# A change to a kernel

A Trainium2 kernel in raw Bass for eight cores. Each change is traced through the code before it is run; then its result is given, and at the end why.

## The inputs

From the reference program:

~~~python
D_MODEL = 1024
BATCH = 8
SEQ = 8192
DEPTH = 1
N_META = 16
BLOCK = 128
PAD = BLOCK - N_META
HG_HEADS = 4
HG_K = 128
HG_V = 128
HG_KW = HG_HEADS * HG_K
HG_VW = HG_HEADS * HG_V
SUB = 16
ATT_HEADS = 8
ATT_KV_HEADS = 2
HEAD_DIM = 64
ATT_QW = ATT_HEADS * HEAD_DIM
ATT_KVW = ATT_KV_HEADS * HEAD_DIM
WINDOW = 128
ROPE_THETA = 10000.0
N_BRANCH = 2
D_FF = ((-(-8 * D_MODEL // 3) + 255) // 256) * 256
EPS = 1e-5
ALPHA = (2.0 * DEPTH) ** 0.25
BETA = (8.0 * DEPTH) ** -0.25
SPLIT_SIZES = (HG_KW, HG_KW, HG_VW, HG_VW, ATT_QW, ATT_KVW, ATT_KVW, N_BRANCH * D_MODEL)
IN_W = sum(SPLIT_SIZES)
kernel_name = "hgrn2_swa_sink_hybrid_deepnorm"
def setup_inputs(seed: int = 0) -> dict:
    key = jax.random.key(seed)
    ks = jax.random.split(key, 18)
    f32 = jnp.float32
    nrm = lambda k, shape, s: jax.random.normal(k, shape, f32) * s
    return {
        "x": nrm(ks[0], (BATCH, SEQ, D_MODEL), 1.0),
        "meta_tokens": nrm(ks[1], (N_META, D_MODEL), 1.0),
        "ln_emb_g": 1.0 + nrm(ks[2], (D_MODEL,), 0.02),
        "ln_emb_b": nrm(ks[3], (D_MODEL,), 0.02),
        "w_in": nrm(ks[4], (DEPTH, D_MODEL, IN_W), D_MODEL ** -0.5),
        "hg_lower_bounds": nrm(ks[5], (DEPTH + 1, HG_KW), 0.1),
        "hg_norm_g": 1.0 + nrm(ks[6], (DEPTH, HG_V), 0.02),
        "attn_sinks": nrm(ks[7], (DEPTH, ATT_HEADS), 0.5),
        "w_branch_hg": nrm(ks[8], (DEPTH, HG_VW, D_MODEL), HG_VW ** -0.5),
        "w_branch_attn": nrm(ks[9], (DEPTH, ATT_QW, D_MODEL), ATT_QW ** -0.5),
        "w_out": nrm(ks[10], (DEPTH, D_MODEL, D_MODEL), BETA * D_MODEL ** -0.5),
        "ln1_g": 1.0 + nrm(ks[11], (DEPTH, D_MODEL), 0.02),
        "ln1_b": nrm(ks[12], (DEPTH, D_MODEL), 0.02),
        "w_ffn_in": nrm(ks[13], (DEPTH, D_MODEL, 2 * D_FF), D_MODEL ** -0.5),
        "w_ffn_out": nrm(ks[14], (DEPTH, D_FF, D_MODEL), BETA * D_FF ** -0.5),
        "ln2_g": 1.0 + nrm(ks[15], (DEPTH, D_MODEL), 0.02),
        "ln2_b": nrm(ks[16], (DEPTH, D_MODEL), 0.02),
    }
~~~

## The kernel

This version passes the check below. Parts that the changes do not touch are left out, as marked.

~~~python
import math
import numpy as np
import concourse.bass as bass
import concourse.mybir as mybir
from concourse.bass_utils import run_bass_kernel_spmd
F32 = mybir.dt.float32
BF16 = mybir.dt.bfloat16
U32 = mybir.dt.uint32
AF = mybir.ActivationFunctionType
ALU = mybir.AluOpType
D = 1024
SEQ = 8192
NTILES = SEQ // 128 + 1
N_META = 16
# ... lines 15 to 22 left out
NT = SEQ // 128
NG = NT // 4
# ... lines 25 to 35 left out
class Sems:
    def __init__(self, nc):
        s = nc.alloc_semaphore
        self.tr, self.mp, self.qf, self.s1 = s("pe_tr"), s("pe_meta"), s("pe_qf"), s("pe_s1")
        self.fa, self.v, self.hg = s("pe_fa"), s("pe_v"), s("pe_hg")
        self.fx, self.fy, self.pv = s("pe_fx"), s("pe_fy"), s("pe_pv")
        self.fo, self.fst = s("pe_fo"), s("pe_fst")
        self.gk, self.br, self.s5 = s("pe_gate"), s("pe_branch"), s("pe_wout")
# ... lines 44 to 56 left out
        self.ss, self.og, self.ao = s("dve_ss"), s("dve_og"), s("dve_ao")
# ... lines 58 to 69 left out
        self.hT = [s("d_hT%d" % i) for i in range(4)]
# ... lines 71 to 73 left out
        self.ogT, self.wq, self.rt = s("d_ogT"), s("d_wq"), s("d_rt")
        self.wg = [s("d_wg%d" % i) for i in range(2)]
        self.wb = [s("d_wb%d" % i) for i in range(2)]
        self.wst, self.rs = s("d_wst"), [s("d_rs%d" % i) for i in range(2)]
# ... lines 78 to 85 stand in the diff
        self.h1s = [s("d_h1s%d" % i) for i in range(3)]
        self.hA = [s("d_hA%d" % i) for i in range(4)]
# ... lines 88 to 106 left out
def build():
# ... lines 108 to 113 left out
    meta = din("meta", [N_META, D])
# ... lines 115 to 134 left out
    amask = din("amask", [128, 128], U32)
# ... lines 136 to 139 left out
    wgb_d = dint("wgb_bf", [8, 128, 3072], BF16)
# ... lines 141 to 166 left out
    qd = sb.many("qd", [128, 4, 4, 128], BF16, 2)
    kd = sb.many("kd", [128, 4, 4, 128], BF16, 2)
    am = sb("am", [128, 128], U32)
# ... lines 170 to 192 left out
    wq = sb("wq", [128, 2048], BF16)
    hT = sb.many("hT", [128, 8, 512], BF16, 3)
    ogT = sb.many("ogT", [128, 4, 512], BF16, 2)
    aoT = sb.many("aoT", [128, 4, 512], BF16, 2)
    wg = sb.many("wg", [128, 2048], BF16, 2)
    wb = sb.many("wb", [128, 1024], BF16, 2)
# ... lines 199 to 204 left out
    flat = lambda t: t[:].rearrange("p a b -> p (a b)")
    x0 = [xA[0][:], xA[1][:], flat(ogT[1]).bitcast(F32), flat(aoT[1]).bitcast(F32)]
# ... lines 207 to 212 stand in the diff
    h1b = sb.many("h1b", [128, D], BF16, 8)
    hA = sb.many("hA", [128, 8, 512], BF16, 2)
# ... lines 215 to 225 left out
    ps = nc.alloc_psum_tensor("ps", [128, 8, 512], F32)
    bank = lambda p, k: ps[:, 2 * p + k, :]
    pair = lambda p: ps[:, 2 * p:2 * p + 2, :].rearrange("p a b -> p (a b)")
    S = Sems(nc)
# ... lines 230 to 239 left out
    n_ln1 = lambda p: N_LN1 + p + 1
# ... lines 241 to 243 left out
    wide = [flat(hT[k]).bitcast(F32) for k in (1, 2)]
    mixb = [xB[:], flat(ogT[0]).bitcast(F32), flat(aoT[0]).bitcast(F32), wide[0][:, 0:D], wide[0][:, D:2 * D],
# ... lines 246 to 251 left out
    def tensor(e):
        def mm8(o, left, right):
            for c in range(8):
                i = e.matmul(o, left(c), right(c), start=(c == 0), stop=(c == 7))
            return i
# ... lines 257 to 270 left out
        def meta_kv():
            wait_cast(C_AKV, C_AKV + 1)
            e.wait_ge(S.tm0, 16)
            mm8(ps[M0:M1, 7, 0:256], lambda c: hTm[:, c, :], lambda c: wakv[:, c, :]).then_inc(S.mp, 1)
        def meta_f(h):
# ... lines 276 to 279 left out
            mm8(ps[:, 6, 16 * h:16 * h + 16], lambda c: w[:, c * 256 + 128:c * 256 + 256], lambda c: hTm[:, c, :]).then_inc(S.mp, 1)
        def meta_state():
            wait_cast(C_V, C_V + 1)
            e.wait_ge(S.mD, 3)
            mm8(ps[M0:M1, 7, :], lambda c: hTm[:, c, :], lambda c: wv[:, c, :]).then_inc(S.mp, 1)
# ... lines 285 to 290 left out
        def qf(g, h):
# ... lines 292 to 294 left out
            else:
                e.wait_ge(S.wq, 16 * (4 * (g - 1) + h + 1))
            if h == 0:
                if g < 2:
                    e.wait_ge(S.htc, 4 * g + 4)
                else:
                    for s in range(4):
                        e.wait_ge(S.hT[s], 16 * (g - 1))
# ... lines 303 to 305 left out
            i.then_inc(S.qf, 1)
        def s1(t):
# ... lines 308 to 312 left out
            mm8(bank(p_s1(t), 1)[:, 0:256], hTs, lambda c: wakv[:, c, :]).then_inc(S.s1, 1)
        def vhg(t):
# ... lines 315 to 318 left out
            mm8(bank(P_VHG[s], 0), hTs, lambda c: wv[:, c, :]).then_inc(S.v, 1)
            mm8(bank(P_VHG[s], 1), hTs, lambda c: whg[:, c, :]).then_inc(S.hg, 1)
# ... lines 321 to 328 left out
        def fo(t):
# ... lines 330 to 341 left out
            i.then_inc(S.fo, 1)
        def fst(t):
# ... lines 344 to 347 left out
            i.then_inc(S.fst, 1)
        def scores(t, which, sem):
# ... lines 350 to 364 left out
            i.then_inc(sem, 1)
        def fx(t):
            e.wait_ge(S.qkT[t % 2], 16 * ((t + 1) // 2))
            if t > 1:
                e.wait_ge(S.ao, t - 1)
# ... lines 370 to 377 left out
        def pv(t):
# ... lines 379 to 382 left out
            if t == 1:
                e.wait_ge(S.sl, 32)
# ... lines 385 to 396 left out
        def gate(g, c, p):
            e.wait_ge(S.wg[c % 2], 16 * ((8 * g + c) // 2 + 1))
            w = wg[c % 2]
            for k in range(2):
                mm8(bank(p, k), lambda q: w[:, q * 256 + k * 128:q * 256 + (k + 1) * 128],
                    lambda q: hT[g % 3][:, q, :]).then_inc(S.gk, 1)
        def branch(g, c, p):
            e.wait_ge(S.wb[c % 2], 16 * ((8 * g + c) // 2 + 1))
            if c == 0:
                e.wait_ge(S.ogT, 16 * (4 * g + 4))
                e.wait_ge(S.ao, 4 * g + 4)
            for k, of in ((0, ogT), (1, aoT)):
                for h in range(4):
                    a = k * 512 + h * 128
                    i = e.matmul(bank(p, k), wb[c % 2][:, a:a + 128], of[g % 2][:, h, :], start=(h == 0), stop=(h == 3))
            i.then_inc(S.br, 1)
# ... lines 413 to 486 left out
        for G in range(1, NG):
# ... lines 488 to 558 left out
            gate(g, 6, P_G[6])
            gate_read(g, 5)
            if nxt:
                qf(G + 1, 2)
            pv(t)
            gate_read(g, 6)
            branch(g, 5, P_B[5])
            if nxt:
                qf_read(G + 1, 2)
            branch(g, 6, P_B[6])
            branch_read(g, 5)
            gate(g, 7, P_G[7])
# ... lines 571 to 574 left out
            branch(g, 7, P_B[7])
# ... lines 576 to 584 left out
            fo(t)
            fst(t)
# ... lines 587 to 589 left out
            if nxt:
                qf(G + 1, 3)
# ... lines 592 to 595 left out
                qf_read(G + 1, 3)
                s1(t + 4)
# ... lines 598 to 636 stand in the diff
        s5(t + 1, 1)
        gate_read(g, 7)
# ... lines 639 to 649 left out
        for E in range(NE):
            for s in range(4):
                e.wait_ge(S.hA[s], 32 * (E + 1))
            for j in range(NJ):
# ... lines 654 to 661 left out
                elif E > 0:
# ... lines 663 to 695 left out
    def scalar(e):
        act = e.activation
        v3 = lambda a: a.rearrange("p (c t) -> p c t", c=8)
        def cast_h(t):
# ... lines 700 to 702 left out
            elif t > 10:
                g, s = gs(t - 2)
                e.wait_ge(S.hT[s], 16 * (g - 1))
# ... lines 706 to 712 left out
        def copy_hT(t):
            g, s = gs(t)
            e.wait_ge(S.tr, t)
            e.copy(out=hT[g][:, :, s * 128:(s + 1) * 128], in_=v3(pair(2))).then_inc(S.htc, 1)
        def ex(t):
            a = 256 if t == 1 else 0
            e.wait_ge(S.fx, t)
            if t == 2:
                e.wait_ge(S.sl, 32)
# ... lines 722 to 731 left out
        def vb_thg(t):
            s = gs(t)[1]
            e.wait_ge(S.v, t)
            if t > 2:
                e.wait_ge(S.fst, t - 2)
            elif t == 2:
                e.wait_ge(S.mp, 7)
            e.copy(out=vb[t % 2][:], in_=bank(P_VHG[s], 0)).then_inc(S.vb, 1)
# ... lines 740 to 742 left out
            act(out=thg[:], in_=bank(P_VHG[s], 1), func=AF.Tanh, scale=0.5).then_inc(S.thg, 1)
        def squares(t):
            e.wait_ge(S.fo, t)
            if t > 1:
                e.wait_ge(S.ogT, 16 * (t - 1))
            for h in range(4):
                sl = slice(h * 128, (h + 1) * 128)
                i = act(out=og[:, sl], in_=ps[:, 7, sl], func=AF.Square, accum_out=ss[t % 2][:, h:h + 1])
            i.then_inc(S.sq, 1)
        def state(t):
            if t <= NT:
                e.wait_ge(S.tm, t)
                if t > 2:
                    e.wait_ge(S.fo, t - 2)
                e.copy(out=Rbf[t % 2][:], in_=Tst[:]).then_inc(S.rbf, 1)
        def gate(g, c, p):
            if 8 * g + c > 1:
                e.wait_ge(S.m12, 8 * g + c - 1)
            else:
                e.wait_ge(S.htc, 8)
            for k in range(2):
                e.wait_ge(S.gk, 2 * (8 * g + c) + k + 1)
                act(out=half(thG[c % 2], k), in_=bank(p, k), func=AF.Tanh, scale=0.5).then_inc(S.gt, 1)
        def mix(t, p):
# ... lines 767 to 772 left out
            if t == NT - 6:
                e.wait_ge(S.br, 8 * (NG - 1))
                e.wait_ge(S.gk, 16 * (NG - 1))
            if t == NT:
                e.wait_ge(S.mt, 8 * NG)
# ... lines 778 to 782 left out
        def tanh_qf(g, h):
            n = 4 * g + h
            e.wait_ge(S.qf, n + 1)
# ... lines 786 to 799 left out
        def denominators(t):
            e.wait_ge(S.pv, t)
            if t > 1:
                e.wait_ge(S.ao, t - 1)
# ... lines 804 to 832 left out
        for k in (0, 2):
# ... lines 834 to 853 left out
            if k == 0:
                e.wait_ge(S.snk, 32)
                for p in (64, 96):
                    act(out=snk[p:p + 1, :], in_=snk[p:p + 1, :], func=AF.Exp).then_inc(S.aset, 1)
# ... lines 858 to 861 left out
                for i in range(2):
                    e.copy(out=erow(EY[i], 96), in_=snk[96:97, :]).then_inc(S.aset, 1)
                e.copy(out=erow(EX[0], 64), in_=snk[64:65, :]).then_inc(S.aset, 1)
# ... lines 865 to 880 left out
        def first_h1(p):
            e.wait_ge(S.hn, n_ln1(p))
            if p == 0:
                e.wait_ge(S.dd, NT)
                e.wait_ge(S.s1, NT)
            e.copy(out=h1b[turn[p]][:], in_=h1[p % 3][:]).then_inc(S.h1b, 1)
        for G in range(NG):
            g = G - 1
            gates, nxt, norm = G > 0, G + 1 < NG, G + 2 < NG
            for s in range(4):
# ... lines 891 to 896 left out
                if gates:
                    if s == 3:
                        mix(t - 7, P_S5[0])
                    else:
                        c = (0, 3, 5)[s]
                        gate(g, c, P_G[c])
                squares(t)
                state(t + 1)
                if gates and s < 3:
                    c = (1, 4, 6)[s]
                    gate(g, c, P_G[c])
                if norm:
                    if s == 3:
# ... lines 910 to 917 stand in the diff
                if nxt:
# ... lines 919 to 931 left out
                if gates and s in (0, 2):
                    c = 2 if s == 0 else 7
# ... lines 934 to 945 stand in the diff
        def silu_c(J):
# ... lines 947 to 952 left out
        def cast_h1(E, p):
            k = turn[p % 8]
            e.wait_ge(S.hn, n_ln1(p))
            e.wait_ge(S.hA[k % 4], 32 * (E + 1))
            e.copy(out=h1b[k][:], in_=h1[p % 3][:]).then_inc(S.h1b, 1)
        e.preload_act_table_set(SET_S)
        e.wait_ge(S.og, NT)
        e.wait_ge(S.fst, NT)
        e.wait_ge(S.ta, NT)
        for E in range(NE):
# ... lines 963 to 985 left out
    def vector(e):
# ... lines 987 to 998 left out
        def ln_centre(n, b, G, r=slice(0, 128)):
            k = n % 2
            stt(out=b[r, :], in0=b[r, :], scalar=mv[k][r, 0:1], in1=G[r, :], op0=ALU.subtract, op1=ALU.mult).then_inc(S.dl, 1)
        def ln_scale(n, b, B, r=slice(0, 128)):
            k = n % 2
            e.wait_ge(S.pw, n)
            e.wait_ge(S.dl, 3 * n)
            stt(out=b[r, :], in0=b[r, :], scalar=rs[k][r, 0:1], in1=B[r, :], op0=ALU.mult, op1=ALU.add).then_inc(S.hn, 1)
# ... lines 1007 to 1012 left out
        def ln0_a(t):
            if t == 1:
                e.wait_ge(S.gemb, 32)
            ln0_stats(t)
            ln_centre(n_ln(t), x0[x_buf(t)[0]], Gemb)
        def ln0_b(t):
            ln_scale(n_ln(t), x0[x_buf(t)[0]], Bemb)
        def ln1_a(p):
            if p == 0:
# ... lines 1022 to 1027 stand in the diff
            A11, A12, A21, A22 = hA[0][:, 0:4, sl], hA[0][:, 4:8, sl], hA[1][:, 0:4, sl], hA[1][:, 4:8, sl]
            tt(out=sA[0][:, :, sl], in0=A11, in1=A22, op=ALU.add)
            tt(out=sA[1][:, :, sl], in0=A21, in1=A11, op=ALU.subtract)
            tt(out=sA[2][:, :, sl], in0=A11, in1=A12, op=ALU.add)
            tt(out=sA[3][:, :, sl], in0=A21, in1=A22, op=ALU.add)
            tt(out=sA[4][:, :, sl], in0=A12, in1=A22, op=ALU.subtract).then_inc(S.su, 1)
# ... lines 1034 to 1040 stand in the diff
                e.wait_ge(S.fo, t - 2)
            e.copy_predicated(out=A_sb[t % 2][:], mask=am[:].unsqueeze(1).to_broadcast([128, 4, 128]),
                              data=ps[:, 6, :].rearrange("p (h t) -> p h t", h=4)).then_inc(S.ap, 1)
        def swish(t):
# ... lines 1045 to 1047 left out
            stt(out=gn2[:], in0=thg[:], scalar=1.0, in1=bank(P_VHG[gs(t)[1]], 1), op0=ALU.add,
# ... lines 1049 to 1061 left out
        def add_state(t):
            T = Tst[:].rearrange("p h v -> p (h v)")
            e.wait_ge(S.fst, t)
# ... lines 1065 to 1071 left out
        def norm_o(t):
# ... lines 1073 to 1075 left out
            for h in range(4):
                sl = slice(h * 128, (h + 1) * 128)
                i = stt(out=og[:, sl], in0=ps[:, 7, sl], scalar=rsn[i2][:, h:h + 1], in1=gn2[:, sl], op0=ALU.mult,
                        op1=ALU.mult)
            i.then_inc(S.og, 1)
        def q_swish(g, h):
            q2 = th[h % 2][:, 0:512]
            e.wait_ge(S.th, 4 * g + h + 1)
            stt(out=q2, in0=q2, scalar=1.0, in1=bank(P_QF[h], 0), op0=ALU.add, op1=ALU.mult).then_inc(S.q2, 1)
# ... lines 1085 to 1088 left out
        def k_decay(g, h):
            e.wait_ge(S.ei, 4 * g + h + 1)
            if g > 1 and h == 0:
                e.wait_ge(S.fo, 4 * (g - 1))
                e.wait_ge(S.fst, 4 * (g - 1))
# ... lines 1094 to 1103 left out
        def attend(t):
# ... lines 1105 to 1109 left out
            if g > 1 and s == 0:
                e.wait_ge(S.br, 8 * (g - 1))
            tt(out=aoT[g % 2][:, :, s * 128:(s + 1) * 128].rearrange("p j (h q) -> p h j q", q=64),
               in0=ps[:, 4, :].rearrange("p (h j q) -> p h j q", h=2, j=4),
               in1=rd[:].rearrange("p (h j q) -> p h j q", h=2, j=4), op=ALU.mult).then_inc(S.ao, 1)
# ... lines 1115 to 1131 left out
        def merge(g, c, p):
            n = 8 * g + c
            e.wait_ge(S.gt, 2 * n + 2)
            e.wait_ge(S.br, n + 1)
            if n > 0:
                e.wait_ge(S.mt, n)
                if c == 0 and 0 < g < NG - 1:
# ... lines 1139 to 1158 left out
        ln0_a(1)
        ln0_b(1)
        e.wait_ge(S.meta, 32)
        ln_stats(2, xB, Gemb, meta_rows)
        ln_centre(2, xB, Gemb, meta_rows)
        e.wait_ge(S.hgc, 16)
        ts(out=lbw[:, 8:9], in0=lbw[:, 8:9], scalar1=0.5, scalar2=None, op0=ALU.mult).then_inc(S.dset, 1)
        tt(out=cC2[:], in0=lbw[:, 0:4], in1=lbw[:, 4:8], op=ALU.subtract).then_inc(S.dset, 1)
        ln_scale(2, xB, Bemb, meta_rows)
        ln0_a(2)
        e.wait_ge(S.aset, 1)
# ... lines 1170 to 1226 left out
        tt(out=slo, in0=snk[64:65, :], in1=slo, op=ALU.subtract).then_inc(S.dset, 1)
# ... lines 1228 to 1247 left out
        for G in range(NG):
            g = G - 1
            gates, nxt, norm = G > 0, G + 1 < NG, G + 2 < NG
            for s in range(4):
                t = 4 * G + s + 1
                if gates and s == 3:
                    merge(g, 7, P_B[7])
                mask_A(t)
# ... lines 1256 to 1263 stand in the diff
                decay_state(t + 1)
# ... lines 1265 to 1277 stand in the diff
                    merge(g, (0, 3, 5)[s], P_B[(0, 3, 5)[s]])
                if nxt:
                    scan(G + 1, s)
                attend(t)
# ... lines 1282 to 1291 stand in the diff
                        q_decay(G + 1, s)
                        rope(t + 4)
                    else:
                        rope(t + 4)
                        q_decay(G + 1, s)
# ... lines 1297 to 1302 stand in the diff
                    e.wait_ge(S.fo, NT)
                    e.wait_ge(S.wso[0], 16 * (NU // 2))
                    e.wait_ge(S.wso[1], 16 * (NU // 2))
                    e.wait_ge(S.qkT[0], 16 * (NT // 2))
# ... lines 1307 to 1316 stand in the diff
            stt(out=z[:], in0=z[:], scalar=mv[k][:, 0:1], in1=G2[:], op0=ALU.subtract, op1=ALU.mult).then_inc(S.dl2, 1)
        def ln2_s(i):
# ... lines 1319 to 1322 left out
        for E in range(NE):
            for j in range(NJ):
                J = NJ * E + j
                a, b = tA[J % 2], tB[J % 2]
# ... lines 1327 to 1333 stand in the diff
                e.wait_ge(S.pr, 7 * J + 4)
                e.wait_ge(S.pb, J + 1)
# ... lines 1336 to 1352 left out
                if part == 0:
                    ln1_a(p)
                elif part == 1:
                    ln1_c(p)
                elif part == 2:
                    ln1_s(p)
            if E + 1 < NE:
                p = 8 * E + 14
                ln1_a(p)
                ln1_c(p)
                ln1_s(p)
# ... lines 1364 to 1393 left out
    def gpsimd(e):
        tt = e.tensor_tensor
        def power(n):
            e.wait_ge(S.ve, n)
            if n == 1:
                e.wait_ge(S.dset, 1)
            tt(out=rs[n % 2][:], in0=rs[n % 2][:], in1=cneg[:, 0:1], op=ALU.pow).then_inc(S.pw, 1)
# ... lines 1401 to 1410 left out
        def scale_branch(h):
            e.wait_ge(S.xbh, 16 * (h + 1))
            if h == 0:
                e.wait_ge(S.dset, 4)
                e.wait_ge(S.qf, 4)
# ... lines 1416 to 1419 left out
        def select(E, h, p1, older, sem):
# ... lines 1421 to 1424 left out
            if sem is not None:
                i.then_inc(sem, 1)
# ... lines 1427 to 1467 left out
        def add_mix(p):
            t = tile1(p)
            e.wait_ge(S.hl[p % 3], 16 * (p // 3 + 1))
            if p % 8 == 0:
                for k in range(2):
                    e.wait_ge(S.rs[k], 8 * (p + 8))
            e.dma_start(out=h1[p % 3][:], in_=rows(r_d, t), accum_op=ALU.add).then_inc(S.ha[p % 3], 16)
# ... lines 1475 to 1483 left out
        e.wait_ge(S.gemb, 32)
# ... lines 1485 to 1488 left out
        power(2)
        power(3)
        cast_qf(1)
        power(4)
        cast_qf(2)
        power(5)
# ... lines 1495 to 1501 left out
        power(6)
        cast(C_V, flat(wv), w_v)
        power(7)
# ... lines 1505 to 1510 left out
        power(8)
        rotate(4)
        power(9)
        affine(7)
        affine(8)
        for G in range(NG):
            g = G - 1
            gates, nxt, norm = G > 0, G + 1 < NG, G + 2 < NG
            for s in range(4):
# ... lines 1520 to 1522 left out
                if nxt and not norm and s == 3:
                    for p in range(3):
                        add_mix(p)
                mask_x(t)
                mask_y(t)
                if gates and s == 1:
# ... lines 1529 to 1539 stand in the diff
                    for k in ((0,), (1, 2))[s % 2]:
                        cast_ffn(u // 4, k)
# ... lines 1542 to 1557 left out
                elif G == 1 and s < 3:
                    for k in range(4 * s - 4, 4 * s):
                        cast(C_O + k, wo[:, k, :], w_o[:, k * 1024:(k + 1) * 1024])
# ... lines 1561 to 1578 stand in the diff
            tt(out=gT[J % NJ][:, 512:1024], in0=tC[J % 2][:], in1=tB[J % 2][:], op=ALU.mult).then_inc(S.g2, 1)
        def power2(i):
# ... lines 1581 to 1583 left out
        e.wait_ge(S.ogT, 16 * NT)
        e.wait_ge(S.pv, NT)
        for E in range(NE):
            for j in range(NJ):
# ... lines 1588 to 1596 left out
                elif E > 0:
                    power2(8 * E - 1)
                p, part = step(E, j - 1)
                if part == 0:
                    power(n_ln1(p))
                if E + 1 < NE and j in (9, 12, 15, 18, 21):
                    add_mix(8 * E + 11 + (j - 9) // 3)
            gated(J)
            if E + 1 < NE:
                power(n_ln1(8 * E + 14))
            for i8 in range(8):
# ... lines 1608 to 1610 left out
                if E + 1 < NE and i8 == 0:
                    power(n_ln1(8 * E + 15))
                if E + 2 < NE and 3 < i8 < 7:
                    add_mix(8 * (E + 2) + i8 - 4)
    def sync(e):
        load = lambda o, i, sem: e.dma_start(out=o, in_=i).then_inc(sem, 16)
        turned = lambda o, i, sem: e.dma_start_transpose(out=o, in_=i).then_inc(sem, 16)
# ... lines 1618 to 1653 left out
        def turn_k(t):
            g, s = gs(t)
            e.wait_ge(S.dd, 4 * g + 4)
            if t > 2:
                e.wait_ge(S.fst, t - 2)
            elif t == 2:
                e.wait_ge(S.mp, 7)
            turned(ktok[t % 2][:], kd[g % 2][:, s, :, :].rearrange("p h t -> p (h t)"), S.kt[t % 2])
        def turn_og(t):
# ... lines 1663 to 1667 left out
            if g > 1 and s == 0:
                e.wait_ge(S.br, 8 * (g - 1))
            turned(ogT[g % 2][:, :, s * 128:(s + 1) * 128], og[:], S.ogT)
        def turn_h(t):
            g, s = gs(t)
            e.wait_ge(S.hbf, t)
            if g > 2:
                e.wait_ge(S.gk, 16 * (g - 2))
            turned(hT[g % 3][:, :, s * 128:(s + 1) * 128], hbf[t % 2][:], S.hT[s])
        def load_wq(n):
            g, h = n // 4 + 1, n % 4
            if g < NG:
                e.wait_ge(S.qf, 4 * g + h)
                if n == 0:
                    e.wait_ge(S.qs, 64)
                load(wq[:], wqf_d[h], S.wq)
        def load_wg(n):
            if n < 8 * NG:
                if n < 8:
                    wait_cast(C_G + 3 * (n % 8), C_G + 3 * (n % 8) + 3)
                if n > 1:
                    e.wait_ge(S.gk, 2 * n - 2)
                else:
                    e.wait_ge(S.qf, 4)
                    e.wait_ge(S.qs, 64)
                load(wg[n % 2][:], wgb_d[n % 8, :, 0:2048], S.wg[n % 2])
        def load_wb(n):
            if n < 8 * NG:
                if n < 8:
                    wait_cast(C_G + 3 * (n % 8), C_G + 3 * (n % 8) + 3)
                if n > 1:
                    e.wait_ge(S.br, n - 1)
# ... lines 1700 to 1705 stand in the diff
        def load_wst(u):
            if u < NU:
                if u > 0:
                    e.wait_ge(S.ws, u)
                load(wst[:].rearrange("p b n -> p (b n)"), w_fi[u // 4, :, u % 4, :], S.wst)
        def store_wso(u):
            if 0 <= u < NU:
                e.wait_ge(S.ws, u + 1)
                load(wfi_d[u // 4, :, u % 4, 0:640], wso[u % 2][:].rearrange("p b n -> p (b n)"), S.wso[u % 2])
        def store_branch(h):
            for cc in range(4):
                c = 4 * h + cc
                load(wgb_d[c, :, 2048:2560].rearrange("p (h n) -> p h n", h=4),
                     mT[:, 4 * h:4 * h + 4, cc * 128:(cc + 1) * 128], S.wbs)
        def load_branch(h):
            e.wait_ge(S.bsc, 2 * h) if h else e.wait_ge(S.mA, 1)
            load(xB[:], w_bh[h], S.xbh)
        def load_h(p):
            if p < 8 * NE:
                if p > 2:
                    e.wait_ge(S.h1s[p % 3], 16 * (p // 3))
                    e.wait_ge(S.h1b, p - 2)
                else:
                    if p == 0:
                        e.wait_ge(S.hbf, NT)
                        for k in range(4):
                            e.wait_ge(S.hs[k], 16 * max(x_buf(t)[1] for t in range(1, NT + 1) if x_buf(t)[0] == k))
                            e.wait_ge(S.hT[k], 16 * (NG - 2))
                load(h1[p % 3][:], rows(h_d, tile1(p)), S.hl[p % 3])
        def store_h1(p):
            e.wait_ge(S.hn, n_ln1(p))
            load(rows(h_d, tile1(p)), h1[p % 3][:], S.h1s[p % 3])
        def turn_h1(p):
            E, k = p // 8, turn[p % 8]
            e.wait_ge(S.h1b, p + 1)
            if p == 0:
                e.wait_ge(S.s1, NT)
                e.wait_ge(S.dd, NT)
                e.wait_ge(S.qk, NT)
                for i in range(2):
                    e.wait_ge(S.qkT[i], 16 * (NT // 2))
            elif p % 8 == 0:
                e.wait_ge(S.pr, 7 * NJ * E)
                e.wait_ge(S.su, 4 * E)
            turned(hA[k // 4][:, :, (k % 4) * 128:(k % 4 + 1) * 128], h1b[k][:], S.hA[k % 4])
        def load_wr(J):
            if J < NJ * NE:
                if J > 2:
                    e.wait_ge(S.pr, 7 * (J - 2))
                for a in range(2):
                    q = (2 * J + a) % 6
                    load(wr[q][:].rearrange("p c m n -> p (c m n)"),
                         wfi_d[J % NJ, :, 2 * a:2 * a + 2, :].rearrange("p c n -> p (c n)"), S.wr[q])
        def load_hr(i):
# ... lines 1760 to 1763 left out
            load(hr[i % 3][:], rows(h_d, i + 1), S.hr[i % 3])
        def store_out(i):
            e.wait_ge(S.hn2, i + 1)
            load(rows(out, i), zb[i % 2][:], S.o[i % 2])
        load_x(1)
        load(Gemb[:], bc(ln_emb_g), S.gemb)
        load(Bemb[:], bc(ln_emb_b), S.gemb)
        load_x(2)
        load(xB[M0:M1, :], meta, S.meta)
        load(rt[M0:M1, :], rope_t[PAD:128, :], S.meta)
# ... lines 1774 to 1780 stand in the diff
        e.wait_ge(S.mA, 1)
        turned(hTm[:], hm[M0:M1, :], S.tm0)
# ... lines 1783 to 1791 left out
        load(wqf_d[0], wq[:], S.qs)
# ... lines 1793 to 1795 left out
        for h in range(1, 4):
            wait_cast(C_QF[h], C_QF[h] + 1)
            load(wqf_d[h], wq0[h] if h == 3 else wq0[h][:], S.qs)
# ... lines 1799 to 1813 left out
        for i in range(2):
            load(EY[i][97:98, :, :], EX[0][64:65, :, :], S.sl)
# ... lines 1816 to 1818 left out
        for G in range(NG):
            g = G - 1
            gates, nxt, norm = G > 0, G + 1 < NG, G + 2 < NG
            n = 8 * g
            for s in range(4):
# ... lines 1824 to 1827 left out
                if G == 1 and s == 0:
                    load_wb(0)
                if gates and s == 0 and G > 1:
                    store_mix(t - 5)
                if gates and s == 1:
                    load_wg(n + 4)
                if gates and s == 3:
# ... lines 1835 to 1843 stand in the diff
                if gates and s == 3:
                    load_wb(n + 9)
                if gates and s == 1:
                    load_wb(n + 4)
# ... lines 1848 to 1850 left out
                if gates:
                    if s == 3:
                        store_mix(t - 7)
                    else:
                        load_wg(n + (2, 5, 7)[s])
                if s < 3:
                    load_x(t + 9)
                if gates and s < 3:
                    load_wg(n + (3, 6, 8)[s])
                if G == 1 and s == 0:
                    load_wb(1)
# ... lines 1862 to 1866 left out
                    turn_k(t + 1)
# ... lines 1868 to 1875 stand in the diff
                    load_wq(4 * G + 1)
                    load_wb(2)
                    load_wb(3)
                if G == 0 and s == 0:
                    load_branch(2)
                elif G == 0 and s == 1:
                    load_wg(0)
                elif G == 0 and s == 2:
                    load_wg(1)
# ... lines 1885 to 1894 left out
                if gates and s < 3 and not (G == 1 and s == 0):
                    load_wb(n + (2, 5, 7)[s])
                    load_wb(n + (3, 6, 8)[s])
                if gates and s == 3:
                    store_mix(t - 5)
                if G == 0 and s > 1:
                    e.wait_ge(S.bsc, 8)
# ... lines 1902 to 1913 stand in the diff
                    load(B1[:], bc(ln1_b), S.gb)
                if G == NG - 2 and s == 1:
                    for p in range(3):
# ... lines 1917 to 1928 stand in the diff
        e.wait_ge(S.tm, NT)
        e.wait_ge(S.ap, NT)
# ... lines 1931 to 1948 stand in the diff
            done = []
            for j in range(NJ + 2):
                J = NJ * E + j
                if 0 < j <= NJ:
                    load_wr(J + 2)
                if E > 0 and j == 2:
                    store_out(8 * E - 1)
                if E == 0:
                    if j == 0:
# ... lines 1958 to 1960 left out
                        e.wait_ge(S.mt, 8 * NG)
                    if 0 < j <= NJ // 2:
                        for k in range(2 * j - 2, 2 * j):
                            load(wfo[:, k, :], wfo_d[k], S.wfo)
                    if j == 13:
                        load(G2[:], bc(ln2_g), S.gb)
                        load(B2[:], bc(ln2_b), S.gb)
# ... lines 1968 to 1970 left out
                if part == 2:
                    store_h1(p)
                p, part = step(E, j - 2)
                if part == 2:
                    load_h(p + 3)
            if E + 1 < NE:
                for p in range(8 * E + 8, 8 * E + 14):
                    turn_h1(p)
                store_h1(8 * E + 14)
                turn_h1(8 * E + 14)
                load_h(8 * E + 17)
# ... lines 1982 to 1999 left out
def _const_tables():
# ... lines 2001 to 2008 left out
    amask = (s[:, None] <= s[None, :]).astype(np.uint32)
    return rope_t, amask
def _in_maps(inputs, cores):
    rope_t, amask = _const_tables()
# ... lines 2013 to 2031 left out
    lb = np.asarray(inputs["hg_lower_bounds"], dtype=np.float32)
# ... lines 2033 to 2061 left out
~~~

## The check

Each version is built for the chip and then run in the instruction-level simulator with its race detector on. The run must end, and the outputs must be finite and agree with the reference within bounds. A version can fail by a data race, a semaphore race, a deadlock, NaN or inf, wrong values, a read of memory that it has not written, or a refusal by the build. The simulator fills memory that was never written with NaN and refuses most reads of bytes that still belong to an earlier tile.

## Change 1, to the kernel above

~~~diff
--- before.py
+++ after.py
@@ -78,8 +78,9 @@
         self.wso = [s("d_wso%d" % i) for i in range(2)]
         self.cv = [s("d_cv%d" % i) for i in range(4)]
         self.qs, self.xbh, self.wbs = s("d_qs"), s("d_xbh"), s("d_wbs")
-        self.gemb, self.meta, self.hgc = s("d_gemb"), s("d_meta"), s("d_hgc")
-        self.am, self.snk, self.sl = s("d_am"), s("d_snk"), s("d_sl")
+        self.gemb, self.meta, self.hgc = s("d_gemb"), s("d_meta"), s("d_hgc_am")
+        self.snk, self.sl = s("d_snk"), s("d_sl")
+        self.lg, self.lb = s("d_last_gate"), s("d_last_branch")
         self.tm0 = s("d_meta_transposes")
         self.hl = [s("d_hl%d" % i) for i in range(3)]
         self.ha = [s("d_ha%d" % i) for i in range(3)]
@@ -207,6 +208,9 @@
     ident, hm = thG[0][:, 0:128], thG[1]
     snk, kdm = m12, A_sb[0]
     wq0 = [wq, wg[0], wg[1], flat(mT)[:, 0:2048]]
+    wgl = [wg[0][:], wg[1][:], wq[:], kd[0][:].rearrange("p a b c -> p (a b c)"), wg[0][:], wg[1][:], wq[:], wg[0][:]]
+    qd0 = qd[0][:].rearrange("p a b c -> p (a b c)")
+    wbl = [wb[0][:], wb[1][:], qd0[:, 0:1024], qd0[:, 1024:2048], wb[0][:], wb[1][:], wb[0][:], wb[1][:]]
     sb = Place(nc, shared_end)
     G1, B1 = sb("G1", [128, D], F32), sb("B1", [128, D], F32)
     h1 = sb.many("h1", [128, D], F32, 3)
@@ -598,39 +602,59 @@
             s5_read(t - 5)
             s5(t - 4, P_S5[3])
         g, t = NG - 1, 4 * NG - 3
+        def last_gate(c, p):
+            sem, n = ((S.wg[0], 4 * g + 1), (S.wg[1], 4 * g + 1), (S.wq, 4 * g + 1), (S.lg, 1), (S.wg[0], 4 * g + 2),
+                      (S.wg[1], 4 * g + 2), (S.wq, 4 * g + 2), (S.wg[0], 4 * g + 3))[c]
+            e.wait_ge(sem, 16 * n)
+            w = wgl[c]
+            for k in range(2):
+                mm8(bank(p, k), lambda q: w[:, q * 256 + k * 128:q * 256 + (k + 1) * 128],
+                    lambda q: hT[g % 3][:, q, :]).then_inc(S.gk, 1)
+        def last_branch(c, p):
+            sem, n = ((S.wb[0], 4 * g + 1), (S.wb[1], 4 * g + 1), (S.lb, 2), (S.lb, 2), (S.wb[0], 4 * g + 2),
+                      (S.wb[1], 4 * g + 2), (S.wb[0], 4 * g + 3), (S.wb[1], 4 * g + 3))[c]
+            e.wait_ge(sem, 16 * n)
+            if c == 0:
+                e.wait_ge(S.ogT, 16 * (4 * g + 4))
+                e.wait_ge(S.ao, 4 * g + 4)
+            for k, of in ((0, ogT), (1, aoT)):
+                for h in range(4):
+                    a = k * 512 + h * 128
+                    i = e.matmul(bank(p, k), wbl[c][:, a:a + 128], of[g % 2][:, h, :], start=(h == 0), stop=(h == 3))
+            i.then_inc(S.br, 1)
         s5_read(t - 4)
-        gate(g, 0, 0)
+        last_gate(0, 0)
         s5_read(t - 1)
-        gate(g, 1, 1)
+        last_gate(1, 1)
         e.wait_ge(S.ao, NT)
-        branch(g, 0, 2)
+        last_branch(0, 2)
         e.wait_ge(S.og, NT)
         e.wait_ge(S.ta, NT)
-        branch(g, 1, 3)
+        last_branch(1, 3)
         gate_read(g, 0)
-        gate(g, 2, 0)
+        last_gate(2, 0)
         gate_read(g, 1)
-        branch(g, 2, 1)
+        last_branch(2, 1)
         branch_read(g, 0)
-        gate(g, 3, 2)
+        last_gate(3, 2)
         branch_read(g, 1)
-        gate(g, 4, 3)
+        last_gate(4, 3)
         gate_read(g, 2)
-        branch(g, 3, 0)
+        last_branch(3, 0)
         branch_read(g, 2)
-        branch(g, 4, 1)
+        last_branch(4, 1)
         gate_read(g, 3)
-        gate(g, 5, 2)
+        last_gate(5, 2)
         gate_read(g, 4)
-        gate(g, 6, 3)
+        last_gate(6, 3)
         branch_read(g, 3)
-        branch(g, 5, 0)
+        last_branch(5, 0)
         branch_read(g, 4)
-        branch(g, 6, 1)
+        last_branch(6, 1)
         gate_read(g, 5)
-        gate(g, 7, 2)
+        last_gate(7, 2)
         gate_read(g, 6)
-        branch(g, 7, 3)
+        last_branch(7, 3)
         branch_read(g, 5)
         s5(t, 0)
         branch_read(g, 6)
@@ -910,8 +934,8 @@
                         cast_h(t + 7)
                 if gates and s == 3:
                     mix(t - 6, P_S5[1])
-                if not nxt:
-                    first_h1(2 * s)
+                if not nxt and s > 0:
+                    first_h1(2 * s - 2)
                 if nxt:
                     tanh_qf(G + 1, s)
                 e.preload_act_table_set(SET_L)
@@ -934,12 +958,16 @@
                     gate(g, c, P_G[c])
                     if nxt:
                         values(t + 4)
-                if not nxt:
-                    first_h1(2 * s + 1)
+                if not nxt and s > 0:
+                    first_h1(2 * s - 1)
         g = NG - 1
         mix(NT - 4, P_S5[3])
         for c in range(8):
             gate(g, c, (0, 1, 0, 2, 3, 2, 3, 2)[c])
+            if c == 0:
+                first_h1(6)
+            elif c == 3:
+                first_h1(7)
         for k in range(4):
             mix(NT - 3 + k, k)
         Q = lambda J, k: ps[:, 4 * (J % 2) + k, :]
@@ -1022,6 +1050,10 @@
                 e.wait_ge(S.gb, 32)
             e.wait_ge(S.ha[p % 3], 16 * (p // 3 + 1))
             ln_stats(n_ln1(p), h1[p % 3], G1, eps=EPS / (ALPHA * ALPHA))
+        def ln1_c(p):
+            ln_centre(n_ln1(p), h1[p % 3], G1)
+        def ln1_s(p):
+            ln_scale(n_ln1(p), h1[p % 3], B1)
         def half_sums(E, s):
             e.wait_ge(S.hA[s], 32 * (E + 1))
             sl = slice(s * 128, (s + 1) * 128)
@@ -1034,7 +1066,7 @@
         def mask_A(t):
             e.wait_ge(S.fa, t)
             if t == 1:
-                e.wait_ge(S.am, 16)
+                e.wait_ge(S.hgc, 32)
             elif t == 2:
                 e.wait_ge(S.mD, 17)
             else:
@@ -1256,8 +1288,8 @@
                 swish(t)
                 if norm:
                     ln0_stats(t + 8)
-                elif not nxt:
-                    ln1_a(2 * s)
+                elif not nxt and s > 0:
+                    ln1_a(2 * s - 1)
                 if gates and s == 1:
                     merge(g, 2, P_B[2])
                 add_state(t)
@@ -1265,13 +1297,13 @@
                 mean_o(t)
                 if norm:
                     ln_centre(n_ln(t + 8), x0[x_buf(t + 8)[0]], Gemb)
-                elif not nxt:
-                    ln_centre(n_ln1(2 * s), h1[(2 * s) % 3], G1)
+                elif not nxt and s > 0:
+                    ln1_c(2 * s - 1)
                 norm_o(t)
                 if norm:
                     ln0_b(t + 8)
-                elif not nxt:
-                    ln_scale(n_ln1(2 * s), h1[(2 * s) % 3], B1)
+                elif not nxt and s > 0:
+                    ln1_s(2 * s - 1)
                 if nxt:
                     q_swish(G + 1, s)
                 if gates and s < 3:
@@ -1282,10 +1314,9 @@
                 if gates and s < 3:
                     merge(g, (1, 4, 6)[s], P_B[(1, 4, 6)[s]])
                 if not nxt:
-                    p = 2 * s + 1
-                    ln1_a(p)
-                    ln_centre(n_ln1(p), h1[p % 3], G1)
-                    ln_scale(n_ln1(p), h1[p % 3], B1)
+                    ln1_a(2 * s)
+                    ln1_c(2 * s)
+                    ln1_s(2 * s)
                 if nxt:
                     k_decay(G + 1, s)
                     if gates and s in (0, 2):
@@ -1297,6 +1328,11 @@
         g = NG - 1
         for c in range(8):
             merge(g, c, (2, 3, 1, 0, 1, 0, 1, 3)[c])
+            if c == 1:
+                ln1_a(7)
+                ln1_c(7)
+            elif c == 2:
+                ln1_s(7)
             if c in (2, 3, 5, 6):
                 if c == 2:
                     e.wait_ge(S.hg, NT)
@@ -1307,10 +1343,6 @@
                     e.wait_ge(S.qkT[1], 16 * (NT // 2))
                 half_sums(0, (2, 3, 5, 6).index(c))
         Q = lambda J, k: ps[:, 4 * (J % 2) + k, :]
-        def ln1_c(p):
-            ln_centre(n_ln1(p), h1[p % 3], G1)
-        def ln1_s(p):
-            ln_scale(n_ln1(p), h1[p % 3], B1)
         def ln2_c(i):
             e.wait_ge(S.dl2, 3 * i + 2)
             z, k = zb[i % 2], 2 + i % 2
@@ -1327,7 +1359,7 @@
                 if E == 0 and j == 0:
                     e.wait_ge(S.ogT, 16 * NT)
                     e.wait_ge(S.pv, NT)
-                if E == 0 and j == 12:
+                if E == 0 and j == 11:
                     e.wait_ge(S.gk, 16 * NG)
                     for k in range(2):
                         e.wait_ge(S.rs[k], 8 * NT)
@@ -1529,11 +1561,11 @@
                     merge(g, 2)
                 if norm:
                     power(n_ln(t + 8))
-                elif not nxt:
-                    power(n_ln1(2 * s))
+                elif not nxt and s > 0:
+                    power(n_ln1(2 * s - 1))
                 norm_o(t)
-                if not nxt and s > 0:
-                    add_mix(2 * s + 2)
+                if not nxt and s > 1:
+                    add_mix(2 * s)
                 u = 8 * (G - 2) + 2 * s
                 if 1 < G and u < NU:
                     weight_sums(u)
@@ -1561,18 +1593,22 @@
                 if nxt:
                     rotate(t + 4)
                 else:
-                    power(n_ln1(2 * s + 1))
-                    add_mix(2 * s + 3)
+                    power(n_ln1(2 * s))
+                    if s > 0:
+                        add_mix(2 * s + 1)
         for c in range(8):
             merge(NG - 1, c)
-            if c == 3:
-                add_mix(10)
+            if c == 1:
+                power(n_ln1(7))
+            elif c in (3, 5):
+                add_mix(8 + c // 4)
+        add_mix(10)
         def gated(J):
             e.wait_ge(S.slc, J + 1)
             e.wait_ge(S.b2, J + 1)
             if J % NJ == 0 and J > 0:
                 e.wait_ge(S.out, 8 * (J // NJ))
-            if J == 12:
+            if J == 11:
                 e.wait_ge(S.gk, 16 * NG)
                 for k in range(2):
                     e.wait_ge(S.rs[k], 8 * NT)
@@ -1700,6 +1736,23 @@
                 else:
                     e.wait_ge(S.wbs, 128)
                 load(wb[n % 2][:], wgb_d[n % 8, :, 2048:3072], S.wb[n % 2])
+        def load_gate(c):
+            g = NG - 1
+            if c == 2:
+                e.wait_ge(S.qf, 4 * NG)
+            elif c == 3:
+                e.wait_ge(S.fo, 4 * g)
+                e.wait_ge(S.fst, 4 * g)
+            else:
+                e.wait_ge(S.gk, 16 * g + (2, 4, 6, 10)[c - 4])
+            load(wgl[c], wgb_d[c, :, 0:2048], (S.wq, S.lg, S.wg[0], S.wg[1], S.wq, S.wg[0])[c - 2])
+        def load_branch_last(c):
+            g = NG - 1
+            if c < 4:
+                e.wait_ge(S.fo, 4 * g)
+            else:
+                e.wait_ge(S.br, 8 * g + (1, 2, 5, 6)[c - 4])
+            load(wbl[c], wgb_d[c, :, 2048:3072], (S.lb, S.lb, S.wb[0], S.wb[1], S.wb[0], S.wb[1])[c - 2])
         def store_mix(t):
             e.wait_ge(S.mx, t)
             load(rows(r_d, t), mix_buf(t), S.rs[t % 2])
@@ -1774,7 +1827,7 @@
         load(lbw[:], hg_c, S.hgc)
         load_x(3)
         load_x(4)
-        load(am[:], amask, S.am)
+        load(am[:], amask, S.hgc)
         for p in (64, 96):
             load(snk[p:p + 1, :], sinks, S.snk)
         store_h(1)
@@ -1835,9 +1888,8 @@
                     load_wg(n + 9)
                 if t > 1:
                     copy_v(t + 1)
-                if not nxt:
-                    if s > 0:
-                        load_h(2 * s + 2)
+                if not nxt and s > 0:
+                    store_h1(2 * s - 2)
                 if norm and s == 3:
                     turn_h(t + 5)
                     turn_h(t + 6)
@@ -1868,8 +1920,9 @@
                 turn_og(t)
                 if norm:
                     store_h(t + 8)
-                elif not nxt:
-                    store_h1(2 * s)
+                elif not nxt and s > 0:
+                    store_h1(2 * s - 1)
+                    load_h(2 * s + 1)
                 if G == 0 and s < 2:
                     load_branch(2 * s + 1)
                 if G == 1 and s == 0:
@@ -1902,12 +1955,16 @@
                     store_branch(s - 2)
                 if norm and s == 3:
                     turn_h(t + 8)
-                if not nxt:
-                    load_h(2 * s + 3)
-                    store_h1(2 * s + 1)
-                    if s > 0:
-                        turn_h1(2 * s - 2)
-                        turn_h1(2 * s - 1)
+                if not nxt and s == 1:
+                    load_gate(2)
+                    load_gate(3)
+                elif not nxt and s == 2:
+                    load_branch_last(2)
+                    load_branch_last(3)
+                if not nxt and s > 0:
+                    turn_h1(2 * s - 2)
+                    load_h(2 * s + 2)
+                    turn_h1(2 * s - 1)
                 if G == NG - 2 and s == 0:
                     e.wait_ge(S.hn, N_LN1)
                     load(G1[:], bc(ln1_g), S.gb)
@@ -1917,12 +1974,20 @@
                         load_h(p)
         n = 8 * (NG - 1)
         store_mix(NT - 4)
+        store_h1(6)
+        load_gate(4)
         turn_h1(6)
-        load_wg(n + 2)
+        load_gate(5)
+        load_branch_last(4)
+        load_h(9)
+        load_branch_last(5)
+        load_gate(6)
+        store_h1(7)
         turn_h1(7)
-        load_wg(n + 3)
-        load_wb(n + 2)
-        load_wb(n + 3)
+        load_gate(7)
+        load_branch_last(6)
+        load_h(10)
+        load_branch_last(7)
         e.wait_ge(S.fo, NT)
         e.wait_ge(S.fst, NT)
         e.wait_ge(S.ao, NT)
@@ -1931,18 +1996,8 @@
         e.wait_ge(S.wso[0], 16 * (NU // 2))
         e.wait_ge(S.wso[1], 16 * (NU // 2))
         wait_cast(C_FF + 3 * NJ - 4, C_FF + 3 * NJ)
-        load_wg(n + 4)
-        load_h(10)
-        load_wr(0)
-        load_wb(n + 4)
-        load_wg(n + 5)
-        load_wb(n + 5)
-        load_wr(1)
-        load_wg(n + 6)
-        load_wb(n + 6)
-        load_wg(n + 7)
-        load_wb(n + 7)
-        load_wr(2)
+        for J in range(3):
+            load_wr(J)
         for k in range(4):
             store_mix(NT - 3 + k)
         for E in range(NE):
~~~

### Trace

1. The hunks in order.
 - `Sems`: `S.am` is removed, `S.hgc` is renamed "d_hgc_am", and `S.lg` and `S.lb` are added.
 - Buffers: `wgl` and `wbl` name `wg`, `wq`, `kd[0]`, `wb` and two halves of `qd[0]` as weights of the last group.
 - Tensor: `last_gate` and `last_branch` replace `gate` and `branch` for g = NG-1, with the same PSUM pairs.
 - Scalar: `first_h1` is shifted by one sub-step; 6 and 7 move into the tail after gates 0 and 3.
 - Vector: `ln1_c` and `ln1_s` move up, `mask_A(1)` waits `S.hgc` at 32, the ln1 steps shift, p = 7 moves between merges 1 and 2, and the `j == 12` wait becomes `j == 11`.
 - GpSimd: `power` and `add_mix` shift, and `J == 12` becomes `J == 11`.
 - Sync: `load_gate` and `load_branch_last` are new; `am` is loaded on `S.hgc`; the h1 loads, stores and turns are reordered; the tail is rewritten.

2. The merged semaphore. Sync issues `load(lbw[:], hg_c, S.hgc)`, `load_x(3)`, `load_x(4)`, `load(am[:], amask, S.hgc)`. Each `load` adds 16 on its own completion, so the total is 32. Two waits are printed: `mask_A(1)` has `e.wait_ge(S.hgc, 32)`, and the vector prologue keeps `e.wait_ge(S.hgc, 16)` right before `ts(out=lbw[:, 8:9], in0=lbw[:, 8:9], ...)` and `tt(out=cC2[:], in0=lbw[:, 0:4], ...)`. The wait at 32 is exact, because it needs both full increments.

3. Can the wait at 16 be met by anything but the `lbw` load? That needs the `am` load to be in flight before the vector engine passes the wait. Nothing between the two `load` lines waits on the vector engine's passing of it. The body of `load_x` is left out; `x0` has four entries, and tiles 3 and 4 look like the first use of entries 2 and 3, so a wait there on a later vector step is not expected. The prologue wait sits after `ln0_b(1)` and the `S.meta` wait, which the sync queue passes over freely. Thus both DMAs can be outstanding at once on `S.hgc`.

4. Does issue on one queue help? The Trainium skill's DMA page says that a DMA's increment is made of up to 16 separate engine completions, that completion is not FIFO per issuing engine, and that two DMAs in flight sharing one semaphore let a wait for the first pass on the second's early completions. So a count of 16 may be part `lbw` and part `am`, while some of `lbw` has not landed. Before the change `am` had `S.am`, and `S.hgc` at 16 had one printed source. This is a wait that different increments can meet. The read of `lbw` is then also not ordered after its load.

5. The new weight buffers with NG = 16, g = 15. Last-group loads of `wg` reach n = 121 through `load_wg(n + 9)` with n = 112. The wait for c = 0 is 4·15+1 = 61 units on `S.wg[0]`, and n = 120 is load 120//2+1 = 61, so it agrees. `S.wq` has 4·15 = 60 earlier loads, so c = 2 waits 61 and c = 6 waits 62. `S.lg` needs 1. `S.lb` gets two loads, and both c = 2 and c = 3 wait for 2, so that shared semaphore is used in full. The counts close.

6. Reuse of the old bytes. `load_gate(2)` waits `S.qf` at 64, the last reader of `wq`. `load_gate(3)` overwrites `kd[0]`: group 14 was its last owner (even), and `S.fo` and `S.fst` at 60 follow that group's work; group 15 uses `kd[1]`. `qd[0]` likewise waits `S.fo` at 60. `load_gate(4)` waits gk 242, that is, gate 0 done before `wg[0]` is rewritten; `load_gate(5)` waits 244, gate 1; `load_gate(6)` waits 246, gate 2 on `wq`; `load_gate(7)` waits 250, gate 4. The branch waits of +1, +2, +5 and +6 are branches 0, 1, 4 and 5, which last read the `wb` slots. All match.

7. Shapes. `kd[0]` per partition is 4·4·128 = 2048 BF16, equal to a `wg` slot. `qd[0]` splits into two 1024 halves, each equal to a `wb` slot. The matmul weights stay SBUF BF16 slices of 128 columns, legal as before. No storage is added.

8. Could the tail lock? Sync: `store_h1(6)` needs LN 6, which vector does at s = 3 with `power(n_ln1(6))` on GpSimd at the same s. `turn_h1(6)` needs `first_h1(6)`, after gate 0, whose weights were loaded earlier. `store_h1(7)` needs `ln1_s(7)` after merge 2, which needs gate 2 (`load_gate(2)` at s = 1) and branch 2 (`load_branch_last(2)` at s = 2). `turn_h1(7)` needs `first_h1(7)` after gate 3, fed by `load_gate(3)`. `load_gate(6)` comes before it and needs only gate 2. Branches 4 and 5 are loaded before `store_h1(7)`. `load_gate(7)` needs gate 4, whose load came first. No cycle appears in the printed lines; the order in `turn` is left out.

9. The h1 sequence. At s = 1: `store_h1(0)`, then `store_h1(1)`, `load_h(3)`, `turn_h1(0)`, `load_h(4)`, `turn_h1(1)`. `load_h(3)` reuses `h1[0]` and waits `S.h1s[0]` at 16 and `S.h1b` at 1, met by `first_h1(0)` at s = 1. `add_mix(3)` is at s = 1 and `add_mix(4)` at s = 2, each after its load. The LN numbers run 0 at s = 0, then 1, 2 at s = 1, 3, 4, then 5, 6, then 7, in the same order on vector and GpSimd.

10. Weighing. The last-group buffers and tail close on their waits. The fault is in the prologue, met before any of the main loop: `e.wait_ge(S.hgc, 16)` now has two unordered DMA sources. It depends on which increments may arrive, not on one lucky schedule, so a race detector over semaphores should flag it. A stale `lbw` value would only follow from it. The forecast is a semaphore race on `S.hgc`.

Verdict before the run: it fails with a semaphore race (chance of passing: 10 in 100).

### Result

The version failed with a semaphore race.

~~~text
SemaphoreRace: DVE (I-26636) waits for semaphore $223 d_hgc_am >= 16, which can be met by SP (I-38518) (incremented it to 16) and also by SP (I-38521) (incremented it to 32): on hardware the wait may pass after either.
~~~

## Trying a fix

Steps 3 and 4 found this fault. The prologue's `e.wait_ge(S.hgc, 16)` is the message's DVE wait; SP I-38518 and I-38521 are the `lbw` and `am` loads. Raising that wait to 32 requires both completions, orders the `lbw` reads and keeps the merged semaphore; `mask_A(1)` already waits for 32.

~~~diff
--- before.py
+++ after.py
@@ -1194,5 +1194,5 @@
         ln_stats(2, xB, Gemb, meta_rows)
         ln_centre(2, xB, Gemb, meta_rows)
-        e.wait_ge(S.hgc, 16)
+        e.wait_ge(S.hgc, 32)
         ts(out=lbw[:, 8:9], in0=lbw[:, 8:9], scalar1=0.5, scalar2=None, op0=ALU.mult).then_inc(S.dset, 1)
         tt(out=cC2[:], in0=lbw[:, 0:4], in1=lbw[:, 4:8], op=ALU.subtract).then_inc(S.dset, 1)
~~~

The two loads add 32 in all, so neither can satisfy the new wait alone. The `am` load stands before sync's `e.wait_ge(S.mA, 1)`, and only `load_x(3)` and `load_x(4)` lie between the two loads; a deadlock would need a hidden wait there on later vector work, which is unlikely. The larger risk is a second fault in the reused last-group buffers or the reordered h1 steps, whose placement is partly left out. Their printed counts close. Chance of passing: 83 in 100.

The patched version passed the check.

The check confirms the one-line repair and finds no second fault, though no run tested the reordered tail alone; the patched version was not run on a chip. The patch cures the fault by asking for both full increments. It gives up an overlap: the `lbw` steps now wait for the `am` load too, issued after `load_x(3)` and `load_x(4)`. The forecast guessed at the left-out body of `load_x`; no deadlock came.

## Why change 1 failed

With two DMAs in flight on one semaphore, a wait for the first DMA's count can pass on engine increments of the second. That is the rule of the Trainium skill's DMA page; the message reports that either of the two loads can meet the wait at 16. Before the change `am` had `S.am`, so one load alone fed `S.hgc`. A chip could read `lbw` before all of it has landed; that harm is reasoned from the rule, and no run showed it.

The trace in hindsight. Steps 3 and 4 decided it. Step 1 is false in part. It says that p = 7 "moves between merges 1 and 2": only `ln1_a(7)` and `ln1_c(7)` stand there, while `ln1_s(7)` follows merge 2, as step 8 has it; nothing in the forecast rests on this. The counts of step 5 hold: `load_wg(n + 9)` is load 121, which is on `wg[1]`, and 121//2+1 = 61 is the wait of c = 1. Step 3 rested on the left-out body of `load_x`; the message settles that no order came from it. Step 8 left `turn` open; the patched version keeps those tail loads, and it ran through in the simulator.

To carry over. When a change moves a DMA onto a semaphore that another DMA already increments, list every wait on that semaphore. For each wait that does not count one of the increments, check that the DMA behind that increment is issued only after the wait has passed, or only after the DMAs that the wait counts have completed. Where neither holds, let the wait count that increment too, or give the DMA its own semaphore.
